# A change to a kernel

A Trainium2 kernel in Tile for eight cores. Each change is traced through the code before it is run; then its result is given, and at the end why.

## The inputs

From the reference program:

~~~python
D_MODEL = 1024
BATCH = 1
SEQ = 1024
DEPTH = 1
DEC_BATCH = 1
DEC_SEQ = 256
PAST_LEN = 128
GRID_W = 64
CHUNK = 128
A_GROUPS = 4
A_WIDTH = 512
A_GC = A_WIDTH // A_GROUPS
POOL_WINDOWS = (2, 4, 8, 16)
B_WIDTH = 512
B_GC = B_WIDTH // len(POOL_WINDOWS)
N_HEADS = 8
N_KV_HEADS = 2
HEAD_DIM = 64
C_WIDTH = N_HEADS * HEAD_DIM
KV_WIDTH = N_KV_HEADS * HEAD_DIM
Q_BLOCK = 128
ROPE_THETA = 10000.0
ROPE_PAIRS_AXIS = HEAD_DIM // 4
D_WIDTH = 512
CONV_W = 3
N_BRANCHES = 4
A_COLS = 2 * A_WIDTH
B_COLS = B_WIDTH
C_COLS = C_WIDTH + 2 * KV_WIDTH
D_COLS = 3 * D_WIDTH
G_COLS = N_BRANCHES * D_MODEL
OFF_A = 0
OFF_B = OFF_A + A_COLS
OFF_C = OFF_B + B_COLS
OFF_D = OFF_C + C_COLS
OFF_G = OFF_D + D_COLS
N_IN = OFF_G + G_COLS
N_EXPERTS = 16
D_FF_EXPERT = 1024
EC_CAPACITY = 2
ALPHA = (2 * DEPTH) ** 0.25
BETA = (8 * DEPTH) ** -0.25
LN_EPS = 1e-5
RMS_EPS = 1e-6
kernel_name = 'hybrid_bidir_encoder_two_groups'
~~~

The reference program's inputs, by name, type and shape, before any split over the cores:

~~~text
x_prompt: bfloat16 [1, 1024, 1024]
x_sample: bfloat16 [1, 256, 1024]
c_prompt: bfloat16 [1, 1024]
c_sample: bfloat16 [1, 1024]
w_ada: bfloat16 [1, 1024, 6144]
b_ada: bfloat16 [1, 6144]
w_in: bfloat16 [1, 1024, 7936]
a_ln_g: bfloat16 [1, 512]
a_ln_b: bfloat16 [1, 512]
a_ws: bfloat16 [1, 4, 128, 128]
a_bs: bfloat16 [1, 4, 128]
b_wg: bfloat16 [1, 4, 128, 128]
b_scale: bfloat16 [1, 512]
c_q_g: bfloat16 [1, 64]
c_k_g: bfloat16 [1, 64]
d_conv: bfloat16 [1, 3, 512]
p_a: bfloat16 [1, 512, 1024]
p_b: bfloat16 [1, 512, 1024]
p_c: bfloat16 [1, 512, 1024]
p_d: bfloat16 [1, 512, 1024]
w_o: bfloat16 [1, 1024, 1024]
ln1_g: bfloat16 [1, 1024]
ln1_b: bfloat16 [1, 1024]
r_w: bfloat16 [1, 1024, 16]
r_b: bfloat16 [1, 16]
e_w1: bfloat16 [1, 16, 1024, 1024]
e_w3: bfloat16 [1, 16, 1024, 1024]
e_w2: bfloat16 [1, 16, 1024, 1024]
ln2_g: bfloat16 [1, 1024]
ln2_b: bfloat16 [1, 1024]
~~~

## The kernel

This version passes the check below. Parts that the changes do not touch are left out, as marked.

~~~python
import numpy as np
from contextlib import ExitStack
import concourse.bass as bass
from concourse import mybir
from concourse.libnrt import PhysicalAddress, get_dma_mask_from_physical, logical_to_physical_core_id
F32 = mybir.dt.float32
BF = mybir.dt.bfloat16
F16 = mybir.dt.float16
AF = mybir.ActivationFunctionType
ALU = mybir.AluOpType
AX = mybir.AxisListType
GROUPS = [list(range(8))]
ALPHA = 2.0 ** 0.25
YS = 1.0 / 16
LN_EPS = 1e-5
RMS_EPS = 1e-6
OFF_C = 1536
OFF_D = 2304
OFF_G = 3840
def input_shard_spec():
    ax = ("core_a", "core_b", "hbm")
    return {
        "e_w1": (None, ax, None, None),
        "e_w3": (None, ax, None, None),
        "e_w2": (None, ax, None, None),
    }
def _core_tables():
# ... lines 28 to 32 left out
    for i in range(8):
# ... lines 34 to 39 left out
        T = np.concatenate([np.full(144, 1024), np.full(48, 256)])
# ... lines 41 to 69 left out
def _dump(nc, name, ap):
    pass
def kernel(tc, ins, outs):
    nc = tc.nc
    es = ExitStack()
    with es:
        _body(nc, tc, ins, outs, es)
def _body(nc, tc, ins, outs, es):
    V, A, G, T, SY = nc.vector, nc.scalar, nc.gpsimd, nc.tensor, nc.sync
    es.enter_context(nc.allow_non_contiguous_dma(reason="small vectors"))
# ... lines 80 to 82 left out
    d_modr = nc.dram_tensor("d_modr", [8, 2, 512], F16)
    d_kvs = nc.dram_tensor("d_kvs", [256, 704], F16)
    d_modr_in = nc.dram_tensor("d_modr_in", [2, 512], F16)
    d_kvs_in = nc.dram_tensor("d_kvs_in", [32, 704], F16)
    d_h2s_in = nc.dram_tensor("d_h2s_in", [32, 1024], F16)
    d_h2s = nc.dram_tensor("d_h2s", [256, 1024], F16)
    cst = es.enter_context(tc.tile_pool(name="cst", bufs=1))
    wx = es.enter_context(tc.tile_pool(name="wx", bufs=1))
    ps = es.enter_context(tc.psum_pool(name="ps", bufs=1))
    def bank(tag="mm", bufs=2, dt=F32, n=512):
        return ps.tile([128, n], dt, name=f"ps_{tag}", tag=tag, bufs=bufs)
    def gbank():
        return bank("gg", 2)
    cc = cst.tile([128, 792], F32, name="cc")
# ... lines 97 to 108 left out
    ident16 = cst.tile([128, 128], F16, name="ident16")
    identb = cst.tile([128, 128], BF, name="identb")
    onesb = cst.tile([128, 128], BF, name="onesb")
    V.memset(onesb[:], 1.0)
    onesf = cst.tile([128, 128], F32, name="onesf")
    V.memset(onesf[:], 1.0)
    epsr = cst.tile([128, 1], F32, name="epsr")
    V.memset(epsr[:], RMS_EPS)
    epsl = cst.tile([128, 1], F32, name="epsl")
    V.memset(epsl[:], LN_EPS)
    epsy = cst.tile([128, 1], F32, name="epsy")
    V.memset(epsy[:], LN_EPS * YS * YS)
    def rstd_of(pool, var, n, eps):
        a = pool.tile([128, 1], F32, name="rs_a", tag="rs_a", bufs=3)
        G.tensor_scalar(out=a[:n], in0=var, scalar1=eps, scalar2=None, op0=ALU.add)
        r = pool.tile([128, 1], F32, name="rs_r", tag="rs_r", bufs=3)
        G.tensor_tensor(out=r[:n], in0=a[:n], in1=negh[:n], op=ALU.pow)
        return r
    def ln_stats(pool, src, n, width):
        st = pool.tile([128, 2, 6], F32, name="bn_st", tag="bn_st", bufs=3)
        nch = width // 512
        for c in range(nch):
            V.bn_stats(out=st[:n, c, :], in_=src[:, c * 512 : (c + 1) * 512])
        mv = pool.tile([128, 2], F32, name="bn_mv", tag="bn_mv", bufs=3)
        V.bn_aggr(out=mv[:n], in_=st[:n, 0:nch, :])
        return mv, rstd_of(pool, mv[:n, 1:2], n, LN_EPS)
# ... lines 135 to 140 left out
    NRING = 9
# ... lines 142 to 149 left out
    def issue(n):
        w = wx.tile([128, 8, 512], BF, name=f"w_{n}", tag="wst", bufs=NRING)
# ... lines 152 to 174 left out
    def pump(done=0, upto=None):
        state[1] += done
        while state[0] < len(order) and state[0] < state[1] + NRING and order[state[0]] != upto:
            issue(order[state[0]])
            state[0] += 1
    keep = es.enter_context(tc.tile_pool(name="keep", bufs=1))
    x1p = keep.tile([128, 1024], F32, name="x1p")
    x1s = keep.tile([128, 256], F32, name="x1s")
    rows = keep.tile([128, 3, 1024], F16, name="rows")
    rowss = keep.tile([128, 4, 256], F16, name="rowss")
    lnr = keep.tile([128, 2, 1024], BF, name="lnr")
    lnh = keep.tile([128, 2, 512], BF, name="lnh")
    lnrs = keep.tile([128, 4, 256], BF, name="lnrs")
    xsq = keep.tile([128, 256], BF, name="xsq")
    h2b = keep.tile([128, 1024], F16, name="h2b")
    h2sb = keep.tile([128, 256], F16, name="h2sb")
    af4 = keep.tile([128, 8, 4], F32, name="af4")
    rwf = keep.tile([128, 8, 16], F32, name="rwf")
    rws = keep.tile([128, 2, 8, 32], F32, name="rws")
    rc1 = keep.tile([128, 2, 16], F32, name="rc1")
    rc0 = keep.tile([128, 2, 16], F32, name="rc0")
    aff = keep.tile([128, 8, 2, 2], F32, name="aff")
    es1 = ExitStack()
    ph = es1.enter_context(tc.tile_pool(name="ph1", bufs=1))
    sched = ExitStack()
    sched.enter_context(tc.manual_schedule())
    cT = ph.tile([128, 2, 8], BF, name="cT")
# ... lines 202 to 205 left out
    xp = ph.tile([128, 1024], BF, name="xp")
    SY.dma_start(out=xp[:], in_=ins["x_prompt"][0, bass.ds(pid * 128, 128), :])
    xs = ph.tile([72, 1024], BF, name="xs")
    V.memset(xs[32:64], 0.0)
    bac = ph.tile([128, 2], BF, name="bac")
# ... lines 211 to 219 left out
    ctb = ph.tile([128, 1120], F32, name="ctb", tag="ctb", bufs=1)
# ... lines 221 to 224 left out
    qg = ph.tile([128, 2], F32, name="qg")
    qgb = ph.tile([128, 2], BF, name="qgb")
# ... lines 227 to 229 left out
    th = ph.tile([128, 16], F32, name="cth")
    A.activation(out=th[:], in_=cT[:].rearrange("p s k -> p (s k)"), func=AF.Tanh, scale=0.5)
    A.preload_act_table_set("natural_log_exp_and_others")
    sc = ph.tile([128, 8, 2], F16, name="sc")
    V.scalar_tensor_tensor(out=sc[:].rearrange("p k s -> p s k"), in0=th[:].rearrange("p (s k) -> p s k", s=2), scalar=1.0, in1=cT[:], op0=ALU.add, op1=ALU.mult)
    modc = ph.tile([128, 4], F32, name="modc")
# ... lines 236 to 239 left out
    def x_stats(src, n):
        mv, rs = ln_stats(ph, src[:n], n, 1024)
        o = ph.tile([128, 1024], F16, name="xhat", tag="xhat", bufs=2)
        xh.append((o, src, n, mv, rs))
    xh = []
    V.scalar_tensor_tensor(out=modc[:].rearrange("p (j s) -> p j s", s=2), in0=pm[:, 0:4].rearrange("p (j s) -> p j s", s=2), scalar=0.5, in1=bac[:].unsqueeze(2).to_broadcast([128, 2, 2]), op0=ALU.mult, op1=ALU.add)
    kA = [ph.tile([128, 1280], F16, name=f"kA{g}") for g in range(2)]
    moda = ph.tile([128, 8, 4], F32, name="moda")
# ... lines 248 to 251 left out
        cx.wait_inc(cx.sems[0], i0, acquire=[moda[:]])
    V.tensor_copy(ident16[:], ident)
    V.tensor_copy(identb[:], ident)
    for o, src, n, mv, rs in xh:
        V.tensor_scalar(out=o[:n], in0=src[:n], scalar1=mv[:n, 0:1], scalar2=rs[:n, 0:1], op0=ALU.subtract, op1=ALU.mult)
    hT = ph.tile([128, 8, 160], F16, name="hT")
    hX = ph.tile([128, 8, 192], F16, name="hX")
# ... lines 259 to 269 left out
    modv = ph.tile([128, 2, 2, 8], F32, name="modv")
# ... lines 271 to 277 left out
    lgb = ph.tile([128, 2, 512], BF, name="lgb")
    SY.dma_start(out=lgb[:, 0, :], in_=ins["a_ln_g"][0:1, :].to_broadcast([128, 512]))
    SY.dma_start(out=lgb[:, 1, :], in_=ins["a_ln_b"][0:1, :].to_broadcast([128, 512]))
    bar = ph.tile([2, 512], BF, name="bar")
    for s in range(2):
        SY.dma_start(out=bar[s : s + 1, :], in_=ins["b_ada"][0:1, bass.ds(pid * 512 + 2048, 512)])
    wgb = ph.tile([128, 4, 128], BF, name="wgb")
    SY.dma_start(out=wgb[:], in_=ins["b_wg"][0].rearrange("g c d -> c g d"))
    bsc = ph.tile([128, 4], BF, name="bsc")
    SY.dma_start(out=bsc[:], in_=ins["b_scale"][0].rearrange("(g p) -> p g", p=128))
    cwb = ph.tile([128, 4, 3], BF, name="cwb")
    for j in range(3):
        SY.dma_start(out=cwb[:, :, j], in_=ins["d_conv"][0, j, :].rearrange("(g p) -> p g", p=128))
    wsr = ph.tile([128, 4, 128], BF, name="wsr")
    SY.dma_start(out=wsr[:], in_=ins["a_ws"][0].rearrange("g p q -> p g q"))
    wss = ph.tile([32, 4, 128], BF, name="wss")
    SY.dma_start(out=wss[:], in_=ins["a_ws"][0, :, bass.ds((pid % 4) * 32, 32), :].rearrange("g p q -> p g q"))
    bsb = ph.tile([128, 4, 160], BF, name="bsb")
# ... lines 296 to 309 left out
    _dump(nc, "hT", hT[:])
    def wform(dst, w, c0, src, n):
        for k in range(8):
            T.matmul(dst, lhsT=w[:, k, c0 : c0 + 128], rhs=src[:, k, 0:n], start=(k == 0), stop=(k == 7))
    v3 = lambda ap: ap.rearrange("p (a n) -> p a n", n=160)
    def rms_rope(pz, nt, gcol, dst, tags):
        n = nt * 160
        sq = ph.tile([128, 320], F32, name="rr_sq", tag="rr_sq", bufs=2)
        lr = ph.tile([128, 320], F32, name="rr_l", tag="rr_l", bufs=2)
# ... lines 319 to 335 left out
    kvm = ph.tile([128, 352], F16, name="kvm")
    kvs = ph.tile([32, 704], F16, name="kvs")
    V.memset(kvm[:, 224:288], 1.0)
    V.memset(kvs[:, 64:128], 1.0)
    qT = ph.tile([128, 4, 160], F16, name="qT")
# ... lines 341 to 354 left out
    def q_mm(j0):
        pq = bank("po", 2)
        for j in range(2):
            for k in range(8):
                for g in range(2):
                    hd = (g * 4 + j0 + j) * 64
                    T.matmul(pq[64 * g : 64 * g + 64, j * 160 : (j + 1) * 160], lhsT=wq[:, k, hd : hd + 64], rhs=hT[:, k, :], start=(k == 0), stop=(k == 7))
        return rms_rope(pq[:, 0:320], 2, 0, qT[:, j0 : j0 + 2, :], ("gg", 2))
# ... lines 363 to 368 left out
    kva = ph.tile([128, 8, 352], F16, name="kva")
# ... lines 370 to 373 left out
        cx.wait_inc(cx.sems[0], i0, acquire=[kva[:]])
# ... lines 375 to 379 left out
    vA = ph.tile([128, 512], F16, name="vA")
# ... lines 381 to 390 left out
    ug = ph.tile([128, 4, 160], F16, name="ug")
    vfs = []
    for (n, c0), pvv in zip(((32, 128), (128, 0)), pvvs):
        vf = ph.tile([128, 512], F32, name="vf", tag="xhat", bufs=2)
# ... lines 395 to 399 left out
    cwf = ph.tile([128, 4, 3], F32, name="cwf")
    zx = ph.tile([128, 4, 192], F32, name="zx")
    cv = ph.tile([128, 768], F32, name="cv")[:].rearrange("p (a n) -> p a n", n=192)
    yd = ph.tile([128, 4, 160], F16, name="yd")
    bscf = ph.tile([128, 4], F32, name="bscf")
    zb = ph.tile([128, 4, 192], F32, name="zb", tag="zbx", bufs=1)
    pool = ph.tile([128, 4, 192], F16, name="pooled")
    modr = ph.tile([2, 512], F16, name="modr")
    def pooling():
        s_a = ph.tile([128, 1024], F32, name="s_a", tag="rt1024", bufs=1)[:, 0:768].rearrange("p (a n) -> p a n", n=192)
        sbcd = ph.tile([128, 1280], F32, name="sbcd", tag="gtc", bufs=1)
# ... lines 411 to 426 left out
    def halo_mm(w, g0):
        pb = gbank()
        for j in range(2):
            wform(pb[:, j * 192 : (j + 1) * 192], w, (g0 + j) * 128, hX, 192)
        return pb[:, 0:384]
    vsm = ph.tile([128, 2, 192], F16, name="vsm")
    vS = ph.tile([128, 512], F16, name="vS")
    def unit_u(g0):
        pu = gbank()
        for j in range(2):
            wform(pu[:, j * 160 : (j + 1) * 160], wu, (g0 + j) * 128, hT, 160)
        A.activation(out=ug[:, g0 : g0 + 2, :].rearrange("p a n -> p (a n)"), in_=pu[:, 0:320], func=AF.Gelu_apprx_tanh)
        if g0:
            A.preload_act_table_set("exp_and_others")
            pump(1)
    def av_norm():
        for (n, c0), vf in zip(((32, 128), (128, 0)), vfs):
            mv, rs = ln_stats(ph, vf[:n], n, 512)
            V.scalar_tensor_tensor(out=vf[:n], in0=vf[:n], scalar=mv[:n, 0:1], in1=lgb[:n, 0, :], op0=ALU.subtract, op1=ALU.mult)
            dst = kvs[:, 192:704] if n == 32 else vA[:]
            V.scalar_tensor_tensor(out=dst, in0=vf[:n], scalar=rs[:n, 0:1], in1=lgb[:n, 1, :], op0=ALU.mult, op1=ALU.add)
        G.dma_start(out=d_kvs_in[:, :], in_=kvs[:])
        with tc.collective(replica_groups=GROUPS, shared_outs=[d_kvs[:, :]], sems=1) as cx:
            i1 = cx.remote_dma_broadcast_einops(d_kvs[:, :].rearrange("r c -> (r c)"), d_kvs_in[:, :].rearrange("r c -> (r c)"), remote_sem=cx.sems[0], repeat="R c -> S (R c)")
            cx.wait_inc(cx.sems[0], i1, acquire=[d_kvs[:, :]])
        G.dma_start(out=vsm[:], in_=d_kvs[:, 0:192].rearrange("(a p) c -> p a c", p=128))
        G.dma_start(out=vS[:], in_=d_kvs[bass.ds((pid // 4) * 128, 128), 192:704])
    def unit_x(g0):
        pb = halo_mm(tiles["wdx"], g0)
        A.activation(out=zx[:, g0 : g0 + 2, :].rearrange("p a n -> p (a n)"), in_=pb, func=AF.Copy)
        if g0:
            pump(1)
    def unit_c(g0):
        pb = halo_mm(tiles["wdc"], g0)
        zz_ = zx[:, g0 : g0 + 2, :].rearrange("p a n -> p (a n)")
        V.tensor_tensor(out=zz_, in0=zz_, in1=pb, op=ALU.mult)
        if g0:
            pump(1)
    def unit_conv(g0):
        if not g0:
            V.tensor_copy(cwf[:], cwb[:])
        for g in (g0, g0 + 1):
            V.tensor_scalar(out=cv[:, g, 1:191], in0=zx[:, g, 0:190], scalar1=cwf[:, g, 0:1], scalar2=None, op0=ALU.mult)
            V.scalar_tensor_tensor(out=cv[:, g, 1:191], in0=zx[:, g, 1:191], scalar=cwf[:, g, 1:2], in1=cv[:, g, 1:191], op0=ALU.mult, op1=ALU.add)
            V.scalar_tensor_tensor(out=cv[:, g, 1:191], in0=zx[:, g, 2:192], scalar=cwf[:, g, 2:3], in1=cv[:, g, 1:191], op0=ALU.mult, op1=ALU.add)
    def unit_b(g0):
        pb = gbank()
        for j in range(2):
            wform(pb[:, j * 160 : (j + 1) * 160], tiles["wdb"], (g0 + j) * 128, hT, 160)
        p3 = pb[:, 0:320].rearrange("p (a n) -> p a n", n=160)
        V.scalar_tensor_tensor(out=yd[:, g0 : g0 + 2, 0:128], in0=p3[:, :, 0:128], scalar=YS, in1=cv[:, g0 : g0 + 2, 8:136], op0=ALU.mult, op1=ALU.mult)
        V.scalar_tensor_tensor(out=yd[:, g0 : g0 + 2, 128:160], in0=p3[:, :, 128:160], scalar=YS, in1=cv[:, g0 : g0 + 2, 152:184], op0=ALU.mult, op1=ALU.mult)
        if g0:
            pump(1)
    def unit_z(g0):
        pb = halo_mm(tiles["wb"], g0)
        A.activation(out=zb[:, g0 : g0 + 2, :].rearrange("p a n -> p (a n)"), in_=pb, func=AF.Copy)
        if g0:
            V.tensor_scalar(out=bscf[:], in0=bsc[:], scalar1=YS, scalar2=None, op0=ALU.mult)
            pump(1)
    def unit_r():
        pr = gbank()
        for k in range(8):
            T.matmul(pr[0:2, :], lhsT=sc[:, k, :], rhs=tiles["war"][:, k, :], start=(k == 0), stop=(k == 7))
        V.scalar_tensor_tensor(out=modr[:], in0=pr[0:2, :], scalar=0.5, in1=bar[:], op0=ALU.mult, op1=ALU.add)
        SY.dma_start(out=d_modr_in[:, :], in_=modr[:])
        pump(1)
        with tc.collective(replica_groups=GROUPS, shared_outs=[d_modr[:, :, :]], sems=1) as cx:
            i2 = cx.remote_dma_broadcast_einops(d_modr[:, :, :].rearrange("r s c -> (r s c)"), d_modr_in[:, :].rearrange("s c -> (s c)"), remote_sem=cx.sems[0], repeat="R c -> S (R c)")
            cx.wait_inc(cx.sems[0], i2, acquire=[d_modr[:, :, :]])
    acc = ph.tile([128, 1280], F32, name="acc", tag="acc", bufs=1)[:].rearrange("p (a n) -> p a n", n=160)
    mT = ph.tile([128, 8, 160], F16, name="mT")
    yb = ph.tile([128, 4, 160], F16, name="yb")
    ya = ph.tile([128, 4, 160], F16, name="ya")
    yc = ph.tile([128, 4, 160], F16, name="yc")
    def gate_mm(bn, hf, d0):
# ... lines 503 to 506 left out
        if bn == "c":
            if not cgates:
                cgates.append(ph.tile([128, 1280], F32, name="gtc", tag="gtc", bufs=1))
            gt = cgates[0][:, (hf * 2 + d0 // 2) * 320 :][:, 0:320]
        else:
            gt = ph.tile([128, 320], F32, name="gt", tag="gt", bufs=2)[:]
        A.activation(out=gt, in_=pg[:, 0:320], func=AF.Tanh, scale=0.5)
        return gt
    def proj_mm(bn, yb_, hf, d0, gt):
# ... lines 516 to 525 left out
        else:
            pr_ = ph.tile([128, 320], F32, name="prd", tag="prd", bufs=2)
# ... lines 528 to 533 left out
    def filler():
# ... lines 535 to 555 left out
        wsT = ph.tile([128, 4, 160], BF, name="wsT")
        V.tensor_copy(wsT[:].rearrange("p g n -> p (g n)"), pt[:, 0:640])
        for g0 in (0, 2):
# ... lines 559 to 563 left out
            sv = ph.tile([128, 320], F32, name="sv", tag="prd", bufs=2)[:].rearrange("p (a n) -> p a n", n=160)
# ... lines 565 to 576 left out
    def fill(n=1):
        for _ in range(n):
            next(fl, None)
    rwb = ph.tile([128, 8, 16], BF, name="rwb")
    rbb = ph.tile([128, 16], BF, name="rbb")
    mvT = ph.tile([128, 2, 2, 8], F16, name="mvT")
    mvf = ph.tile([128, 2, 2, 8], F32, name="mvf")
# ... lines 584 to 596 left out
    def params_mod():
        for v in range(2):
            for s in range(2):
                SY.dma_start(out=mvT[:, v, s, :], in_=d_modr[2 + 2 * v : 4 + 2 * v, s, :].rearrange("a (p k) -> a p k", k=8))
        for v in range(3):
            SY.dma_start(out=rows[:, v, :].rearrange("p (a c) -> p a c", a=2), in_=d_modr[2 * v : 2 * v + 2, 0:1, :].rearrange("a s c -> s a c").to_broadcast([128, 2, 512]))
        for j in range(4):
            pj = slice(32 * j, 32 * j + 32)
            SY.dma_start(out=rowss[pj], in_=d_modr[j // 2 :: 2, 1:2, (j % 2) * 256 : (j % 2) * 256 + 256].rearrange("v s c -> s v c").to_broadcast([32, 4, 256]))
    sc2p = ph.tile([128, 1120], F32, name="sc2p", tag="ctb", bufs=1)[:, 0:1024]
    sc2s = ph.tile([128, 256], F32, name="sc2s")[:]
    def params_use():
# ... lines 609 to 614 left out
        rsum = ph.tile([128, 4, 16], F32, name="rsum")
        rsh = ph.tile([128, 2, 8, 16], F32, name="rsh", tag="prd", bufs=2)
# ... lines 617 to 626 left out
    qA = [ph.tile([128, 4, 128], F16, name=f"qA{g}") for g in range(2)]
    qS = [ph.tile([128, 4, 32], F16, name=f"qS{g}") for g in range(2)]
# ... lines 629 to 635 left out
    mx = ph.tile([128, 16], F32, name="mx")
    mxs = ph.tile([128, 2], F32, name="mxs")
# ... lines 638 to 660 left out
    m8 = ph.tile([128, 10], F32, name="m8")
# ... lines 662 to 664 left out
    mhi = ph.tile([128, 10], F16, name="mhi")
    V.tensor_copy(mhi[:], m8[:])
    mpd = ph.tile([128, 2, 128], F16, name="mpd")
# ... lines 668 to 685 left out
    yt = ph.tile([128, 2, 4, 2, 64], F16, name="yt")
    def finish_pv(po, s, nj):
        rc = ph.tile([128, 2, 4], F32, name="rc", tag="rc", bufs=2)
        for g in range(2):
            o3 = po[g][:, 0 : nj * 65].rearrange("p (j d) -> p j d", d=65)
            V.reciprocal(rc[:, g, 0:nj], o3[:, :, 64 - 64 * g])
            V.scalar_tensor_tensor(out=yt[:, s, 0:nj, g, :], in0=o3[:, :, g : 64 + g], scalar=YS, in1=rc[:, g, 0:nj].unsqueeze(2).to_broadcast([128, nj, 64]), op0=ALU.mult, op1=ALU.mult)
    zz = ph.tile([1, 260], F16, name="zz")
# ... lines 694 to 697 left out
    def pv_mm(r, g, pe):
        for j in range(4):
            T.matmul(po[g][:, j * 65 : j * 65 + 65], lhsT=pe[:, j * 128 : (j + 1) * 128], rhs=kva[:, r, 160 + 127 * g : 225 + 127 * g], start=False, stop=False)
    pl_ = pooling()
    next(pl_)
    prev = None
    for r in range(8):
        for g in range(2):
            pS = bank()
            T.matmul(pS[:], lhsT=kA[g][:, r * 128 : (r + 1) * 128], rhs=qA[g][:].rearrange("p j t -> p (j t)"), start=True, stop=True)
            pe = ph.tile([128, 512], F16, name="pexp", tag="pexp", bufs=3)
            A.activation(out=pe[:], in_=pS[:], func=AF.Exp)
# ... lines 710 to 723 left out
        if r >= 2:
            next(pl_, None)
    pv_mm(*prev)
    for g in range(2):
        T.matmul(po[g][:, 0:260], lhsT=zz[:, 0:128], rhs=zz[:], start=False, stop=True)
    finish_pv(po, 0, 4)
    fill(8)
# ... lines 731 to 733 left out
    for a in range(2):
        pS = bank()
        for g in range(2):
            T.matmul(pS[:, g * 128 : (g + 1) * 128], lhsT=kA[g][:, 1024 + a * 128 : 1152 + a * 128], rhs=qS[g][:].rearrange("p j t -> p (j t)"), start=True, stop=True)
        pe = ph.tile([128, 512], F16, name="pexp", tag="pexp", bufs=3)
        A.activation(out=pe[:, 0:256], in_=pS[:, 0:256], func=AF.Exp)
# ... lines 740 to 748 left out
    for j in range(4):
        T.transpose(pt[:, j * 128 : (j + 1) * 128], yt[:, 0, j].rearrange("p g d -> p (g d)"), ident16[:])
    T.transpose(pt[:, 512:640], yt[:, 1, 0].rearrange("p g d -> p (g d)"), ident16[:])
    V.tensor_copy(yc[:, :, 0:128], pt[:, 0:512].rearrange("p (j t) -> p j t", j=4))
    V.tensor_copy(yc[:, :, 128:160], pt[:, 512:640].rearrange("p (j t) -> p j t", j=4))
# ... lines 754 to 761 left out
    def stats_q(pool, src):
        st = pool.tile([128, 6], F32, name="qs_st", tag="qs_st", bufs=2)
        V.bn_stats(out=st[:], in_=src)
        mq = pool.tile([128, 2], F32, name="qs_mq", tag="qs_mq", bufs=2)
        V.bn_aggr(out=mq[:], in_=st[:])
        V.scalar_tensor_tensor(out=mq[:, 1:2], in0=mq[:, 0:1], scalar=mq[:, 0:1], in1=mq[:, 1:2], op0=ALU.mult, op1=ALU.add)
        pq_ = bank("tr", 2)
        T.matmul(pq_[:, 0:2], lhsT=m4, rhs=mq[:], start=True, stop=True)
        yield
        mm = pool.tile([128, 3], F32, name="qs_mm", tag="qs_mm", bufs=2)
        V.tensor_copy(mm[:, 0:2], pq_[:, 0:2])
        V.tensor_tensor(out=mm[:, 2:3], in0=mm[:, 0:1], in1=mm[:, 0:1], op=ALU.mult)
        V.tensor_tensor(out=mm[:, 2:3], in0=mm[:, 1:2], in1=mm[:, 2:3], op=ALU.subtract)
        rs = rstd_of(pool, mm[:, 2:3], 128, LN_EPS)
        yield mm[:, 0:1], rs[:, 0:1]
    stt = V.scalar_tensor_tensor
    sums = ph.tile([128, 8], F32, name="sums")
    sqj = ph.tile([128, 1024], F16, name="sqj", tag="xhat", bufs=2)
    def centred(src, c):
        mu = sums[:, c + 2 : c + 3]
        V.tensor_scalar(out=mu, in0=sums[:, c : c + 1], scalar1=sums[:, c + 1 : c + 2], scalar2=1.0 / 1024, op0=ALU.add, op1=ALU.mult)
        A.activation(out=sqj[:], in_=src, func=AF.Square, scale=-1.0, bias=mu, accum_out=sums[:, c + 3 : c + 4])
        a = ph.tile([128, 1], F32, name="rs_a", tag="rs_a", bufs=3)
        G.tensor_scalar(out=a[:], in0=sums[:, c + 3 : c + 4], scalar1=1.0 / 1024, scalar2=LN_EPS, op0=ALU.mult, op1=ALU.add)
        r = ph.tile([128, 1], F32, name="rs_r", tag="rs_r", bufs=3)
        G.tensor_tensor(out=r[:], in0=a[:], in1=negh, op=ALU.pow)
        return mu, r
    tp = ph.tile([128, 1024], F32, name="rt", tag="rt1024", bufs=1)
    tq = ph.tile([128, 256], F32, name="rt", tag="rt256", bufs=1)
    pys = []
    for hf in range(2):
        py = bank()
        for k in range(8):
            T.matmul(py[:], lhsT=mT[:, k, 0:128], rhs=wo[hf][:, k, :], start=(k == 0), stop=(k == 7))
        pys.append(py)
    pyq = gbank()
    for k in range(8):
        for j in range(4):
            T.matmul(pyq[32 * j : 32 * j + 32, 0:256], lhsT=mT[:, k, 128:160], rhs=wo[j // 2][:, k, (j % 2) * 256 : (j % 2) * 256 + 256], start=(k == 0), stop=(k == 7))
    for hf in range(2):
        hc = slice(hf * 512, (hf + 1) * 512)
        stt(out=tp[:, hc], in0=pys[hf][:], scalar=0.5 / YS, in1=rows[:, 0, hc], op0=ALU.mult, op1=ALU.mult)
        stt(out=tp[:, hc], in0=xp[:, hc], scalar=ALPHA, in1=tp[:, hc], op0=ALU.mult, op1=ALU.add, accum_out=sums[:, hf : hf + 1])
    mu1, rs = centred(tp[:], 0)
    stt(out=tq[:], in0=pyq[:, 0:256], scalar=0.5 / YS, in1=rowss[:, 0, :], op0=ALU.mult, op1=ALU.mult)
    stt(out=tq[:], in0=xsq[:], scalar=ALPHA, in1=tq[:], op0=ALU.mult, op1=ALU.add)
    tn = ph.tile([128, 1280], F32, name="tn", tag="acc", bufs=1)[:, 0:1024]
    stt(out=tn, in0=tp[:], scalar=mu1, in1=lnr[:, 0, :], op0=ALU.subtract, op1=ALU.mult)
    sq1 = stats_q(ph, tq[:])
    next(sq1)
    for hf in range(2):
        hc = slice(hf * 512, (hf + 1) * 512)
        stt(out=x1p[:, hc], in0=tn[:, hc], scalar=rs[:, 0:1], in1=lnr[:, 1, hc], op0=ALU.mult, op1=ALU.add, accum_out=sums[:, 4 + hf : 5 + hf])
    muq, rsq = next(sq1)
    mu2, rs2 = centred(x1p[:], 4)
    x1T = ph.tile([128, 1280], F32, name="x1T", tag="gtc", bufs=1)[:].rearrange("p (k n) -> p k n", k=8)
    for d in range(0, 8, 4):
# ... lines 819 to 821 left out
        if d:
            A.activation(out=x1T[:, d : d + 4, 0:128], in_=pt[:].rearrange("p (a n) -> p a n", a=4), func=AF.Copy)
        else:
            V.tensor_copy(x1T[:, d : d + 4, 0:128], pt[:].rearrange("p (a n) -> p a n", a=4))
    stt(out=tq[:], in0=tq[:], scalar=muq, in1=lnrs[:, 0, :], op0=ALU.subtract, op1=ALU.mult)
    stt(out=x1s[:], in0=tq[:], scalar=rsq, in1=lnrs[:, 1, :], op0=ALU.mult, op1=ALU.add)
    pt = gbank()
    for k in range(8):
        for j in range(4):
            pj = slice(32 * j, 32 * j + 32)
            T.matmul(pt[pj, k * 32 : k * 32 + 32], lhsT=x1s[pj, k::8], rhs=cc[pj, 32 * j : 32 * j + 32], start=True, stop=True)
    A.activation(out=x1T[:, :, 128:160], in_=pt[:, 0:256].rearrange("p (k n) -> p k n", k=8), func=AF.Copy)
    sq2 = stats_q(ph, x1s[:])
    next(sq2)
    stt(out=tp[:], in0=x1p[:], scalar=mu2, in1=sc2p, op0=ALU.subtract, op1=ALU.mult)
    muq2, rsq2 = next(sq2)
    lg = keep.tile([128, 2, 16], F32, name="lg")
    plt = bank()
# ... lines 840 to 844 left out
    lgT = ph.tile([128, 256], F32, name="lgT", tag="gt", bufs=2)
    A.activation(out=lgT[:, 0:128], in_=plt[:, 0:128], func=AF.Copy)
    A.activation(out=lgT[:, 128:256].rearrange("p (j t) -> p j t", j=4), in_=plt[:, 128:160].unsqueeze(1).to_broadcast([128, 4, 32]), func=AF.Copy)
    pl = bank()
    T.matmul(pl[:, 0:16], lhsT=lgT[:, 0:128], rhs=sel16, start=True, stop=True)
    pl2 = pl[:, 16:32]
    T.matmul(pl2, lhsT=lgT[:, 128:256], rhs=sel16, start=True, stop=True)
    for s, p_, mu_, rs_ in ((0, pl, mu2, rs2[:, 0:1]), (1, pl2, muq2, rsq2)):
        stt(out=lg[:, s, :], in0=rc1[:, s, :], scalar=mu_, in1=p_[:, 0:16], op0=ALU.mult, op1=ALU.subtract)
    for s, p_, mu_, rs_ in ((0, pl, mu2, rs2[:, 0:1]), (1, pl2, muq2, rsq2)):
        stt(out=lg[:, s, :], in0=lg[:, s, :], scalar=rs_, in1=rc0[:, s, :], op0=ALU.mult, op1=ALU.subtract)
    nm = keep.tile([128, 2], F32, name="nm")
    V.tensor_reduce(out=nm[:], in_=lg[:], axis=AX.X, op=ALU.min)
    sm = keep.tile([128, 2], F32, name="sm")
    for s in range(2):
        A.activation(out=lg[:, s, :], in_=lg[:, s, :], func=AF.Exp, scale=-1.0, bias=nm[:, s : s + 1], accum_out=sm[:, s : s + 1])
    rc_ = keep.tile([128, 2], F32, name="rcs")
    V.reciprocal(rc_[:], sm[:])
    V.tensor_tensor(out=aff[:].rearrange("p s q e -> p q s e"), in0=lg[:].rearrange("p q (s e) -> p q s e", e=2), in1=rc_[:].unsqueeze(2).unsqueeze(3).to_broadcast([128, 2, 8, 2]), op=ALU.mult)
    with tc.collective(replica_groups=GROUPS, shared_outs=[af4[:]], sems=1) as cx:
        i0 = cx.remote_dma_broadcast_einops(af4[:], aff[:].rearrange("p s q e -> p s (q e)"), remote_sem=cx.sems[0], rearrange="R p S f -> S p R f")
        cx.wait_inc(cx.sems[0], i0, acquire=[af4[:]])
    stt(out=h2b[:], in0=tp[:], scalar=rs2[:, 0:1], in1=rows[:, 1, :], op0=ALU.mult, op1=ALU.add)
    stt(out=tq[:], in0=x1s[:], scalar=muq2, in1=sc2s, op0=ALU.subtract, op1=ALU.mult)
    stt(out=h2sb[:], in0=tq[:], scalar=rsq2, in1=rowss[:, 1, :], op0=ALU.mult, op1=ALU.add)
    for j in range(4):
        SY.dma_start(out=d_h2s_in[:, j * 256 : (j + 1) * 256], in_=h2sb[32 * j : 32 * j + 32, :])
# ... lines 872 to 875 left out
    m = es.enter_context(tc.tile_pool(name="moe", bufs=1, reuse_waits="tile"))
    h2a = m.tile([128, 8, 1024], F16, name="h2a", tag="big", bufs=1)
    h2sa = m.tile([128, 2, 1024], F16, name="h2sa", tag="hs", bufs=1)
# ... lines 879 to 881 left out
        cx.wait_inc(cx.sems[1], i1, acquire=[h2a[:]])
        cx.wait_inc(cx.sems[2], i2, acquire=[d_h2s[:, :]])
    x1h = m.tile([128, 2, 512], F32, name="x1h")
# ... lines 885 to 892 left out
    afs = m.tile([128, 2, 2], F32, name="afs")
    for b in range(4):
        V.tensor_copy(afs[32 * b : 32 * b + 32], af4[32 * b : 32 * b + 32, b::4, 2:4])
    afr = m.tile([128, 2, 1280], F32, name="afr")
    pump(2)
    selT = m.tile([128, 2, 1024], F16, name="selT")
    selTs = m.tile([128, 2, 256], F16, name="selTs")
    sel = m.tile([128, 8, 2, 128], F16, name="sel")
    sels = m.tile([128, 2, 2, 128], F16, name="sels")
    def cmp(out, row, col, op):
        V.tensor_scalar(out=out, in0=row, scalar1=col, scalar2=None, op0=op)
    def rows_p(e, hf):
        pa = gbank()
        for i in range(4):
            r = hf * 4 + i
            T.matmul(pa[:, i * 128 : (i + 1) * 128], lhsT=af4[:, r, e : e + 1].to_broadcast([128, 128]), rhs=ident, start=True, stop=True)
        A.activation(out=afr[:, e, hf * 512 : (hf + 1) * 512], in_=pa[:], func=AF.Copy)
    def rows_s(e):
        pa = gbank()
        for r in range(8):
            T.matmul(pa[:, r * 32 : (r + 1) * 32], lhsT=af4[0:32, r, 2 + e : 3 + e].to_broadcast([32, 128]), rhs=ident[0:32, 0:32], start=True, stop=True)
        A.activation(out=afr[:, e, 1024:1280], in_=pa[:, 0:256], func=AF.Copy)
    def rank_sample(e):
# ... lines 916 to 918 left out
        for a in range(2):
            cm = m.tile([128, 256], BF, name="cmps", tag="cmps", bufs=2)
# ... lines 921 to 924 left out
            tie = m.tile([128, 128], BF, name="ties", tag="tie", bufs=4)
# ... lines 926 to 928 left out
        yield
        T.matmul(prs[:, 0:256], lhsT=onesb[:], rhs=cms[0][:], start=True, stop=False)
        for a in range(2):
            T.matmul(prs[:, a * 128 : (a + 1) * 128], lhsT=onesb[:], rhs=ties[a][:], start=False, stop=False)
        T.matmul(prs[:, 0:256], lhsT=onesb[:], rhs=cms[1][:], start=False, stop=True)
        yield
        V.tensor_scalar(out=selTs[:, e, :], in0=prs[:, 0:256], scalar1=iota32, scalar2=None, op0=ALU.is_equal)
        yield
        pt = bank("tr", 2, F16, 1024)
        for a in range(2):
            T.transpose(pt[:, a * 128 : (a + 1) * 128], selTs[:, e, a * 128 : (a + 1) * 128], ident16[:])
        A.activation(out=sels[:, :, e, :], in_=pt[:, 0:256].rearrange("p (a c) -> p a c", a=2), func=AF.Copy)
        yield
    def rank(e):
        prk = [bank("po", 2), bank("po", 2)]
        cf, tie = {}, {}
        def compare(i):
            col = af4[:, i, e : e + 1]
            tie[i] = m.tile([128, 128], BF, name="tie", tag="tie", bufs=4)
            cm = m.tile([128, 8, 128], BF, name="cmpt", tag="cmpt", bufs=3)
            cf[i] = cm[:].rearrange("p a n -> p (a n)")
            cmp(cf[i][:, 0 : (i + 1) * 128], afr[:, e, 0 : (i + 1) * 128], col, ALU.is_lt)
            if i < 7:
                cmp(cf[i][:, (i + 1) * 128 :], afr[:, e, (i + 1) * 128 : 1024], col, ALU.is_le)
            V.scalar_tensor_tensor(out=tie[i][:], in0=afr[:, e, i * 128 : (i + 1) * 128], scalar=col, in1=ult, op0=ALU.is_equal, op1=ALU.mult)
        def count(i):
            q = (i % 4) * 128
            if i:
                T.matmul(prk[i // 4][:, q : q + 128], lhsT=onesb[:], rhs=tie[i][:], start=False, stop=False)
            for hf in range(2):
                T.matmul(prk[hf][:], lhsT=onesb[:], rhs=cf[i][:, hf * 512 : hf * 512 + 512], start=(i == 0), stop=(i == 7))
            if not i:
                T.matmul(prk[0][:, q : q + 128], lhsT=onesb[:], rhs=tie[i][:], start=False, stop=False)
        compare(0)
        yield
# ... lines 964 to 975 left out
        for hf in range(2):
            pt = bank("tr", 2, F16, 1024)
            for i in range(4):
                T.transpose(pt[:, i * 128 : (i + 1) * 128], selT[:, e, (hf * 4 + i) * 128 : (hf * 4 + i + 1) * 128], ident16[:])
            A.activation(out=sel[:, hf * 4 : hf * 4 + 4, e, :], in_=pt[:, 0:512].rearrange("p (i c) -> p i c", c=128), func=AF.Copy)
        if e == 0:
# ... lines 982 to 984 left out
    afh = m.tile([128, 2, 10, 2], F16, name="afh")
    afc = m.tile([128, 2, 10], F32, name="afc")
    G.tensor_copy(afc[:, :, 0:8].rearrange("p e r -> p r e"), af4[:, :, 0:2])
    G.tensor_copy(afc[:, :, 8:10].rearrange("p e a -> p a e"), afs[:])
    G.tensor_copy(afh[:, :, :, 0], afc[:])
    G.tensor_tensor(out=afh[:, :, :, 1], in0=afc[:], in1=afh[:, :, :, 0], op=ALU.subtract)
    gt2 = m.tile([128, 2], F32, name="gt2")
    gts = m.tile([128, 2], F32, name="gts")
    def gate_of(e):
        pg = bank("tr", 2)
        for i in range(8):
            T.matmul(pg[:, 0:2], lhsT=sel[:, i, e, :], rhs=afh[:, e, i, :], start=(i == 0), stop=(i == 7))
        V.tensor_reduce(out=gt2[:, e : e + 1], in_=pg[:, 0:2], axis=AX.X, op=ALU.add)
        pg = bank("tr", 2)
        for a in range(2):
            T.matmul(pg[:, 0:2], lhsT=sels[:, a, e, :], rhs=afh[:, e, 8 + a, :], start=(a == 0), stop=(a == 1))
        V.tensor_reduce(out=gts[:, e : e + 1], in_=pg[:, 0:2], axis=AX.X, op=ALU.add)
    def gather(e, xg):
        for d in range(0, 8, 2):
            pg = gbank()
            for a2 in range(2):
                dc = slice((d + a2) * 128, (d + a2 + 1) * 128)
                for i in range(8):
                    T.matmul(pg[:, a2 * 160 : a2 * 160 + 128], lhsT=h2a[:, i, dc], rhs=sel[:, i, e, :], start=(i == 0), stop=(i == 7))
                for a in range(2):
                    T.matmul(pg[:, a2 * 160 + 128 : a2 * 160 + 160], lhsT=h2sa[:, a, dc], rhs=sels[:, a, e, 0:32], start=(a == 0), stop=(a == 1))
            V.tensor_copy(xg[:, d : d + 2, :].rearrange("p a n -> p (a n)"), pg[:, 0:320])
            yield
    def up(e, xg, aT):
        for f in range(8):
# ... lines 1015 to 1021 left out
            sa = m.tile([128, 160], F32, name="sa", tag="sa", bufs=2)
            A.activation(out=sa[:], in_=pa[:, 0:160], func=AF.Silu)
            V.scalar_tensor_tensor(out=aT[:, f, :], in0=sa[:], scalar=YS, in1=pa[:, 160:320], op0=ALU.mult, op1=ALU.mult)
            if f % 4 == 3:
                pump(2)
            yield
    xgs = [m.tile([128, 8, 160], F16, name="xg", tag="xg", bufs=2) for e in range(2)]
    aTs = [m.tile([128, 8, 160], F16, name="aT", tag="aT", bufs=2) for e in range(2)]
# ... lines 1030 to 1034 left out
    for i in range(11):
        next(r0_)
        if 3 <= i < 7:
            next(s0_)
    steps0 = [gather(0, xgs[0])] * 4 + [up(0, xgs[0], aTs[0])] * 8
    next(r1_)
    for i, g_ in enumerate(steps0):
        next(r1_, None)
        if 5 <= i < 9:
            next(s1_)
        if i == 10:
            gate_of(0)
        next(g_)
    for _ in gather(1, xgs[1]):
        pass
# ... lines 1050 to 1054 left out
    ogs = m.tile([128, 2, 1024], F16, name="ogs", tag="hs", bufs=1)
# ... lines 1056 to 1064 left out
    ysd = m.tile([128, 8, 256], F16, name="ysd")
    yrs = m.tile([128, 8, 256], F16, name="yrs")
    for r in range(0, 8, 2):
        py = gbank()
        for r2 in range(2):
            for e in range(2):
                for j in range(4):
                    T.matmul(py[32 * j : 32 * j + 32, r2 * 256 : r2 * 256 + 256], lhsT=selTs[:, e, (r + r2) * 32 : (r + r2 + 1) * 32], rhs=ogs[:, e, j * 256 : (j + 1) * 256], start=(e == 0), stop=(e == 1))
        V.tensor_copy(ysd[:, r : r + 2, :].rearrange("p a n -> p (a n)"), py[:])
    with tc.collective(replica_groups=GROUPS, shared_outs=[yrs[:]], sems=1) as cx:
        i0 = cx.remote_dma_broadcast_einops(yrs[:], ysd[:], remote_sem=cx.sems[0], rearrange="R p S f -> S p R f")
        cx.wait_inc(cx.sems[0], i0, acquire=[yrs[:]])
    def norm_of(mq, mat, eps):
        V.scalar_tensor_tensor(out=mq[:, 1:2], in0=mq[:, 0:1], scalar=mq[:, 0:1], in1=mq[:, 1:2], op0=ALU.mult, op1=ALU.add)
        yield
        pq_ = bank("tr", 2)
        T.matmul(pq_[:, 0:2], lhsT=mat, rhs=mq[:], start=True, stop=True)
        mm = m.tile([128, 3], F32, name="fs_mm", tag="fs_mm", bufs=2)
        V.tensor_copy(mm[:, 0:2], pq_[:, 0:2])
        V.tensor_tensor(out=mm[:, 2:3], in0=mm[:, 0:1], in1=mm[:, 0:1], op=ALU.mult)
        V.tensor_tensor(out=mm[:, 2:3], in0=mm[:, 1:2], in1=mm[:, 2:3], op=ALU.subtract)
        rs = m.tile([128, 1], F32, name="fs_rs", tag="fs_rs", bufs=2)
        A.activation(out=rs[:], in_=mm[:, 2:3], func=AF.Ln, bias=eps[:, 0:1])
        A.activation(out=rs[:], in_=rs[:], func=AF.Exp, scale=-0.5)
        return mm[:, 0:1], rs[:, 0:1]
    def moments(t):
        st = m.tile([128, 6], F32, name="fs_st", tag="fs_st", bufs=2)
        V.bn_stats(out=st[:], in_=t)
        mq = m.tile([128, 2], F32, name="fs_mq", tag="fs_mq", bufs=2)
        V.bn_aggr(out=mq[:], in_=st[:])
        return mq
    def final_sample():
        t = m.tile([128, 256], F32, name="ft", tag="ft256", bufs=2)[:]
        py = bank("po", 2)
        for r in range(8):
            T.matmul(py[:, :256], lhsT=ident16[:], rhs=yrs[:, r, :], start=(r == 0), stop=(r == 7))
        stt(out=t, in0=py[:, :256], scalar=1.0 / YS, in1=rowss[:, 3, :], op0=ALU.mult, op1=ALU.mult)
        stt(out=t, in0=x1s[:], scalar=ALPHA, in1=t, op0=ALU.mult, op1=ALU.add)
        mu, rs = yield from norm_of(moments(t), m4, epsl)
        stt(out=t, in0=t, scalar=mu, in1=lnrs[:, 2, :], op0=ALU.subtract, op1=ALU.mult)
        yield
        stt(out=fos[:], in0=t, scalar=rs, in1=lnrs[:, 3, :], op0=ALU.mult, op1=ALU.add)
        yield
    def final_prompt(W, src, x1, g_, b_, mat, fo, tag):
        py = bank(tag, 2)
        T.matmul(py[:, :W], lhsT=idA, rhs=x1, start=True, stop=False)
        yield
        for r in range(8):
            T.matmul(py[:, :W], lhsT=ident16[:], rhs=src[:, r, :], start=False, stop=(r == 7))
        yield
        mu, rs = yield from norm_of(moments(py[:, :W]), mat, epsy)
        t = m.tile([128, W], F32, name="ft", tag=f"ft{W}", bufs=1 if W == 512 else 2)[:]
        stt(out=t, in0=py[:, :W], scalar=mu, in1=g_, op0=ALU.subtract, op1=ALU.mult)
        yield
        stt(out=fo, in0=t, scalar=rs, in1=b_, op0=ALU.mult, op1=ALU.add)
        yield
    fos = m.tile([128, 256], BF, name="fos", tag="cmps", bufs=2)
    fins = m.tile([128, 8, 256], BF, name="fins")
    fS = final_sample()
    idA = m.tile([128, 160], F32, name="idA", tag="sa", bufs=2)[:, 0:128]
    G.tensor_scalar(out=idA, in0=ident, scalar1=ALPHA * YS, scalar2=None, op0=ALU.mult)
    og = m.tile([128, 2, 1024], F16, name="og")
    for hf in range(2):
        hc = slice(hf * 512, (hf + 1) * 512)
        for e in range(2):
            po_ = gbank()
            for f in range(8):
                T.matmul(po_[:], lhsT=aTs[e][:, f, 0:128], rhs=tiles[f"w2{e}{hf}"][:, f, :], start=(f == 0), stop=(f == 7))
            stt(out=og[:, e, hc], in0=po_[:], scalar=gt2[:, e : e + 1], in1=g2r[:, hc], op0=ALU.mult, op1=ALU.mult)
            if hf or e:
                next(fS)
    with tc.collective(replica_groups=GROUPS, shared_outs=[fins[:]], sems=1) as cx:
        i0 = cx.remote_dma_broadcast_einops(fins[:], fos[:], remote_sem=cx.sems[0], repeat="R p c -> S p R c")
        cx.wait_inc(cx.sems[0], i0, acquire=[fins[:]])
    for j in range(4):
        SY.dma_start(out=outs[1][0, :, j * 256 : (j + 1) * 256].rearrange("(r t) c -> t r c", r=8), in_=fins[32 * j : 32 * j + 32])
    ysend = m.tile([128, 8192], F16, name="ysend", tag="fy", bufs=1)
    yrecv = m.tile([128, 8192], F16, name="yrecv", tag="big", bufs=1)
    fin0 = wx.tile([128, 8, 512], BF, name="fin0", tag="wst", bufs=NRING)
    fin1 = wx.tile([128, 8, 512], BF, name="fin1", tag="wst", bufs=NRING)
    for f_ in (fin0, fin1):
        G.memset(f_[:].rearrange("p r c -> p (r c)").bitcast(F32), 0.0)
    f1v = fin1[:].rearrange("p r c -> p (r c)")
    part = lambda t, i: (t[:, 0:4096], t[:, 4096:6144], t[:, 6144:8192])[i].rearrange("p (r c) -> p r c", r=8)
    fins3 = [fin0[:]] + [f1v[:, h * 2048 : h * 2048 + 2048].rearrange("p (r c) -> p r c", r=8) for h in range(2)]
    PIECES = ((0, 64, 512), (64, 32, 256), (96, 32, 256))
    def combine(i, acts):
        t0, n, W = PIECES[i]
        for r in range(8):
            py = bank()
            for e in range(2):
                for c in range(1024 // W):
                    T.matmul(py[n * c : n * c + n, 0:W], lhsT=selT[:, e, r * 128 + t0 : r * 128 + t0 + n], rhs=og[:, e, c * W : c * W + W], start=(e == 0), stop=(e == 1))
            if r in acts:
                A.activation(out=part(ysend, i)[:, r, :], in_=py[:, 0:W], func=AF.Copy)
            else:
                V.tensor_copy(part(ysend, i)[:, r, :], py[:, 0:W])
            yield
    fop = [m.tile([128, 512], BF, name="fop", tag="cmpt", bufs=3) for h in range(2)]
    fo3 = [fop[0][:], fop[1][:, 0:256], fop[1][:, 256:512]]
    fP = [final_prompt(512, part(yrecv, 0), x1h[:, 0, :], lnh[:, 0, :], lnh[:, 1, :], m2, fo3[0], "po")]
    fP += [final_prompt(256, part(yrecv, 1 + h), x1h[:, 1, h * 256 : h * 256 + 256], lnrs[:, 2, :], lnrs[:, 3, :], m4, fo3[1 + h], ("po", "gg")[h]) for h in range(2)]
    odd = (1, 3, 5, 7)
    c0_, c1_, c2_ = combine(0, odd), combine(1, odd), combine(2, odd)
    a2a = dict(rearrange="R p S f -> S p R f")
    for _ in c0_:
        pass
    with tc.collective(replica_groups=GROUPS, shared_outs=[part(yrecv, i) for i in range(3)], sems=3) as cx:
        n0 = cx.remote_dma_broadcast_einops(part(yrecv, 0), part(ysend, 0), remote_sem=cx.sems[0], **a2a)
        for _ in c1_:
            pass
        n1 = cx.remote_dma_broadcast_einops(part(yrecv, 1), part(ysend, 1), remote_sem=cx.sems[1], **a2a)
        cx.wait_inc(cx.sems[0], n0, acquire=[part(yrecv, 0)])
        for _ in c2_:
            pass
        for f_ in fP:
            next(f_)
        n2 = cx.remote_dma_broadcast_einops(part(yrecv, 2), part(ysend, 2), remote_sem=cx.sems[2], **a2a)
        cx.wait_inc(cx.sems[1], n1, acquire=[part(yrecv, 1)])
        cx.wait_inc(cx.sems[2], n2, acquire=[part(yrecv, 2)])
    o3 = outs[0][0].rearrange("(r t) c -> t r c", r=8)
    def deliver(i):
        for arm in tc.SwitchCoreId([mybir.EngineType.Pool], n=256):
            rank = arm.logical % 8
            first = arm.logical - rank
            phys = [logical_to_physical_core_id(first + r, arm.node_id_4, trn_type="TRN2") for r in range(8)]
            to = PhysicalAddress.from_phys(phys[0])
            masks = [get_dma_mask_from_physical(p, phys[0]) for p in phys]
            cx.remote_dma(fins3[i][:, rank, :], fo3[i], remote_sem=cx.sems[i], pid=to.pnc, routing_id=to.rid, dma_engine_mask=masks[rank])
            if rank == 0:
                cx.wait_inc(cx.sems[i], sum(bin(k).count("1") for k in masks), acquire=[fins3[i]])
        t0, n, W = PIECES[i]
        for c in range(1024 // W):
            (A if c % 2 and i == 2 else SY).dma_start(out=o3[t0 : t0 + n, :, c * W : (c + 1) * W], in_=fins3[i][n * c : n * c + n])
    with tc.collective(replica_groups=GROUPS, shared_outs=fins3, sems=3) as cx:
        for i in (0, 1, 0, 0, 1, 0):
            next(fP[i])
        deliver(0)
        for i in (1, 1, 2):
            next(fP[i])
        deliver(1)
        for i in (2, 2, 2):
            next(fP[i])
        deliver(2)
    sched.close()
~~~

## The check

Each version is built for the chip and then run in the instruction-level simulator with its race detector on. The run must end, and the outputs must be finite and agree with the reference within bounds. A version can fail by a data race, a semaphore race, a deadlock, NaN or inf, wrong values, a read of memory that it has not written, or a refusal by the build. The simulator fills memory that was never written with NaN and refuses most reads of bytes that still belong to an earlier tile. Tile gives a tile its slot at its first write; tiles of one tag take their slots in the order in which the code first writes them, while other ready work may be reordered; a deadlock over slots is found when the kernel is built.

## Change 1, to the kernel above

~~~diff
--- before.py
+++ after.py
@@ -1107,14 +1107,19 @@
         yield
     def final_prompt(W, src, x1, g_, b_, mat, fo, tag):
         py = bank(tag, 2)
-        T.matmul(py[:, :W], lhsT=idA, rhs=x1, start=True, stop=False)
+        t = m.tile([128, W], F32, name="ft", tag=f"ft{W}", bufs=1 if W == 512 else 2)[:]
+        y = py[:, :W]
+        if W < 512:
+            T.matmul(y, lhsT=idA, rhs=x1, start=True, stop=False)
         yield
         for r in range(8):
-            T.matmul(py[:, :W], lhsT=ident16[:], rhs=src[:, r, :], start=False, stop=(r == 7))
-        yield
-        mu, rs = yield from norm_of(moments(py[:, :W]), mat, epsy)
-        t = m.tile([128, W], F32, name="ft", tag=f"ft{W}", bufs=1 if W == 512 else 2)[:]
-        stt(out=t, in0=py[:, :W], scalar=mu, in1=g_, op0=ALU.subtract, op1=ALU.mult)
+            T.matmul(y, lhsT=ident16[:], rhs=src[:, r, :], start=(r == 0 and W == 512), stop=(r == 7))
+        if W == 512:
+            stt(out=t, in0=x1, scalar=ALPHA * YS, in1=y, op0=ALU.mult, op1=ALU.add)
+            y = t
+        yield
+        mu, rs = yield from norm_of(moments(y), mat, epsy)
+        stt(out=t, in0=y, scalar=mu, in1=g_, op0=ALU.subtract, op1=ALU.mult)
         yield
         stt(out=fo, in0=t, scalar=rs, in1=b_, op0=ALU.mult, op1=ALU.add)
         yield
@@ -1177,8 +1182,8 @@
         cx.wait_inc(cx.sems[0], n0, acquire=[part(yrecv, 0)])
         for _ in c2_:
             pass
-        for f_ in fP:
-            next(f_)
+        for i in (0, 0, 1, 2):
+            next(fP[i])
         n2 = cx.remote_dma_broadcast_einops(part(yrecv, 2), part(ysend, 2), remote_sem=cx.sems[2], **a2a)
         cx.wait_inc(cx.sems[1], n1, acquire=[part(yrecv, 1)])
         cx.wait_inc(cx.sems[2], n2, acquire=[part(yrecv, 2)])
@@ -1197,13 +1202,13 @@
         for c in range(1024 // W):
             (A if c % 2 and i == 2 else SY).dma_start(out=o3[t0 : t0 + n, :, c * W : (c + 1) * W], in_=fins3[i][n * c : n * c + n])
     with tc.collective(replica_groups=GROUPS, shared_outs=fins3, sems=3) as cx:
-        for i in (0, 1, 0, 0, 1, 0):
+        for i in (1, 0, 0, 2, 0):
             next(fP[i])
         deliver(0)
-        for i in (1, 1, 2):
+        for i in (1, 2, 1, 1):
             next(fP[i])
         deliver(1)
-        for i in (2, 2, 2):
+        for i in (2, 2):
             next(fP[i])
         deliver(2)
     sched.close()
~~~

### Trace

1. The diff in order.
 - `final_prompt` head: `t` (tag `ft512` with one slot, or `ft256` with two) is now requested before the first yield. `y` names the PSUM view `py[:, :W]`. The `idA` matmul runs only for W = 256.
 - Summing part: eight `ident16` matmuls, `start=(r == 0 and W == 512)`. For W = 512 a new Vector op writes `t` from `x1`, the constant ALPHA * YS and PSUM `y`; then `y = t`.
 - Tail: `moments(y)` and the subtract read `y`, which is `t` for W = 512 and PSUM for W = 256.
 - First collective: `for i in (0, 0, 1, 2)` replaces one step of each generator.
 - Last collective: step lists become (1, 0, 0, 2, 0), (1, 2, 1, 1), (2, 2).

2. Does each generator still write its output before delivery? The yields are: after the first matmul, after the eight sums, inside `norm_of`, after the subtract, after `fo`. Five steps put `fo` out.
 - fP[0]: 2 in the first collective, then 3 in (1, 0, 0, 2, 0). That is 5 before `deliver(0)`.
 - fP[1]: 1, then 1, then 3 in (1, 2, 1, 1). That is 5 before `deliver(1)`.
 - fP[2]: 1, 1, 1, 2. That is 5 before `deliver(2)`.
 No `next` goes past the end, so no StopIteration arises.

3. Who writes `part(yrecv, 0)` before fP[0]'s second step, now inside the first collective? `cx.wait_inc(cx.sems[0], n0, acquire=[part(yrecv, 0)])` stands above `for _ in c2_`, so it precedes the moved `next(fP[0])`. The matmuls read `src[:, r, :]`, r = 0..7, of columns 0:4096, exactly the acquired view. A read of a shared output inside its own collective is ordered by that acquire, not by the closing of the block. Parts 1 and 2 land in columns 4096:6144 and 6144:8192, so their later arrival touches none of those bytes.

4. Are the parts 1 and 2 reads still behind their waits? fP[1] and fP[2] take only step one in the first collective, which reads `idA` and `x1h`. Their second steps come in the last collective, after `wait_inc(cx.sems[1], ...)` and `wait_inc(cx.sems[2], ...)`. Both acquires are earlier in the code.

5. Could the earlier wait on TensorE close a cycle across cores? TensorE stops at fP[0]'s r = 0 until part 0 has come from all peers. Each peer's n0 needs only c0_, which is complete in program order before. On TensorE, c2_'s matmuls precede the stopped ones; on Vector, c2_'s copies precede the new `stt`; on Scalar nothing is added. So n2, which needs `part(ysend, 2)`, does not depend on the stopped matmuls. The Pool-side order n0, n1, wait 0, n2 is as before. TensorE's later stop for part 2 sits in fP[2]'s second step, and n2 is issued before that on every core. No edge leads back.

6. Semaphores: no `remote_dma`, count or `wait_inc` changes; n0, n1, n2 and the mask sums are untouched. There is no new increment to confuse a wait.

7. Is the accumulation started properly without the `idA` matmul? W = 512: r = 0 has start=True, r = 1..6 neither flag, r = 7 stop. The Trainium skill's PSUM page says the first matmul must clear the written-bits of its bank; r = 0 does so over the 512 fp32 columns, one whole bank. W = 256: `start=True` on the `idA` matmul, start=False for r = 0..7, stop at 7. No other group opens in these banks meanwhile: fP[0] and fP[1] hold the two `po` banks, fP[2] a `gg` bank, and `norm_of` uses `tr`.

8. Does delaying fP[0]'s first write upset the `po` order? Its tile() comes in step one and its first write in step two, and `(0, 0, 1, 2)` runs both before fP[1] is entered. First writes stay fP[0], fP[1]. Vector reading fP[0]'s bank while TensorE writes `idA` into fP[1]'s is an access to two different banks.

9. Is the new `stt` legal? in0 is `x1h[:, 0, :]`, [128, 512] F32 in SBUF; in1 is PSUM [128, 512] F32; out is `t`, F32 SBUF. That is one PSUM tensor input, which the Trainium skill's PSUM page allows (two would read the second as zeros). `x1h` was read by TensorE through the same view before, so its bytes exist by then; the writer's lines 885 to 892 are left out, but the read moves no earlier than the old `idA` matmul.

10. Values: formerly PSUM held ALPHA*YS*x1 + sum of r; now `t = x1 * (ALPHA*YS) + y`. Same scale, so `epsy` = LN_EPS*YS*YS still suits it. The [128, 512] span stays within the 512-wide `bn_stats` calls used in `ln_stats`. The later `stt(out=t, in0=y, ...)` runs in place with identical shape and address, so each element is read for its own result. Rounding differs only at fp32 level.

11. Slots for `t`. `ft512` has one user, fully written by the new op before any read. `ft256` has `final_sample`, fP[1], fP[2] over two slots. First writes come at step four: fP[1] in (1, 2, 1, 1), fP[2] in (2, 2). This is the order of their tile() calls. fP[2] takes the other slot or waits for a finished reader, with no crossing.

12. Now fP[1] and fP[2] overlap between step three and four: does `fs_mq` (two slots) hold? First writes run sample, fP[0], fP[1], fP[2]. fP[2]'s takes the slot of fP[0], whose last read is the `m4`/`m2`-style matmul in fP[0]'s step four, before `deliver(0)`. fP[1]'s is live in the other slot. `fs_st` is consumed at once by `bn_aggr`. `fs_mm` and `fs_rs` are first written in step four; fP[1] finishes step five before fP[2] begins step four. `tr` banks follow the same order. No slot waits on a later instruction.

13. Outputs: `fo3[0]` is written first, then both halves of `fop[1]` by fP[1] and fP[2]; first-write order on `cmpt` is kept. fP[2] writes its half after `deliver(1)` reads columns 0:256, disjoint from 256:512.

14. Forecast: no fault survived. The riskiest new access is TensorE's read of `part(yrecv, 0)` inside the collective, closed by the `wait_inc(cx.sems[0], n0, acquire=[part(yrecv, 0)])` above it. Some doubt remains about the builder's treatment of that early read, though `deliver` likewise reads `fins3[i]` by DMA inside its collective after its own acquire. The version is expected to pass.

Verdict before the run: it passes the check (chance of passing: 88 in 100).

### Result

The version passed the check.

## Why change 1 passed

A near version failed with a data race:

~~~text
concourse.bass_interp.WorkerRaceCondition: Worker process crashed during simulation: 1 (exit code 1), 3 (exit code 1), 4 (exit code 1), 5 (exit code 1), 6 (exit code 1), 7 (exit code 1)
Worker 1 raised bass_rust.RaceCondition: Multi-core race on yrecv_2901: prior op issued by core 0, current op issued by core 0 (detected on core 0)
READ(yrecv_2901) without proper synchronization with prior op WRITE(yrecv_2901) that updates collective_3_88 to 18, but this READ only waited on collective_3_88 >= 16.
[cut]
~~~

From that version to this one:

~~~diff
--- before.py
+++ after.py
@@ -1183,5 +1183,5 @@
         for _ in c2_:
             pass
-        for i in (0, 0, 1, 1, 2):
+        for i in (0, 0, 1, 2):
             next(fP[i])
         n2 = cx.remote_dma_broadcast_einops(part(yrecv, 2), part(ysend, 2), remote_sem=cx.sems[2], **a2a)
@@ -1203,5 +1203,5 @@
             (A if c % 2 and i == 2 else SY).dma_start(out=o3[t0 : t0 + n, :, c * W : (c + 1) * W], in_=fins3[i][n * c : n * c + n])
     with tc.collective(replica_groups=GROUPS, shared_outs=fins3, sems=3) as cx:
-        for i in (0, 0, 2, 0):
+        for i in (1, 0, 0, 2, 0):
             next(fP[i])
         deliver(0)
~~~

The easiest place to break was fP[1]'s second step, whose eight matmuls read `part(yrecv, 1)`. Here `wait_inc` only declares a count: this core's later reads and writes of its `acquire=` buffers wait for it (settled fact). So a read traced above `cx.wait_inc(cx.sems[1], n1, acquire=[part(yrecv, 1)])` is not held for that count. In this version `for i in (0, 0, 1, 2)` gives fP[1] only its first step there, the `idA` matmul on `x1h`; the second comes from `for i in (1, 0, 0, 2, 0)`, below the declaration. fP[0]'s early second step reads part 0, declared above `c2_`.

The near version ran `(0, 0, 1, 1, 2)`: fP[1] read part 1 before its acquire, although the `sems[0]` acquire stood above it. The message says a READ of yrecv waited only for `collective_3_88 >= 16` while a WRITE brings it to 18. Likely the semaphore is `sems[1]`: its earlier 16 (from an earlier collective) satisfies the wait, and 18 is the first sender's 2 of the new sixteen. The message names neither piece nor matmul. The lists are the only lines that differ.

The trace in hindsight. The forecast was right. Step 4 decided it: fP[1] and fP[2] reach their second steps after the acquires of `sems[1]` and `sems[2]`. Step 3 closes the early read of part 0 correctly. Step 5 has two false phrases. "The Pool-side order n0, n1, wait 0, n2": here `wait_inc` without `block_collective` executes nothing, so no wait 0 stands on Pool between n1 and n2; the readers of part 0 are held. "n0 needs only c0_": it also writes peers' `yrecv`, whose tag `big` was `h2a`'s, so earlier `gather` reads matter; no cycle follows. The step counts, five per generator, recount correctly. Step 9 leaned on left-out lines for `x1h`'s writer. The pass settles step 14's doubt about the read of part 0 inside its collective, in the simulator; chip not run.

To carry over. When a step of a generator is moved across collective code, check for each piece that its `wait_inc` with that piece in `acquire=` is traced before the step that reads it; another piece's acquire does not order it.
